# A change to a kernel

A Trainium2 kernel in Tile. Each change is traced through the code before it is run; then its result is given, and at the end why.

## The inputs

From the reference program:

~~~python
D_MODEL = 1024
BATCH = 1
SEQ = 1024
DEPTH = 1
GRID_W = 64
CTX_LEN = 256
N_MIXERS = 4
EPS = 1e-6
N_MOD = 6
FNET_GROUPS = 4
FNET_GROUP_DIM = D_MODEL // FNET_GROUPS
NA_HEADS = 16
NA_HEAD_DIM = D_MODEL // NA_HEADS
NA_WIN_ROWS = 8
NA_WIN_COLS = 16
SG_CHUNK = 128
SG_GROUPS = 4
SG_DIM = D_MODEL
SG_GROUP_DIM = SG_DIM // SG_GROUPS
ATT_HEADS = 16
ATT_KV_HEADS = 4
ATT_GROUP = ATT_HEADS // ATT_KV_HEADS
ATT_HEAD_DIM = D_MODEL // ATT_HEADS
ATT_Q_BLOCK = 128
ROPE_THETA = 10000.0
FFN_DIM = 2816
FFN_CONV = 3
DEPTH_2 = 2
ROPE_BASE = 10000.0
NORM_EPS = 1e-6
MLA_HEADS = D_MODEL // 128
MLA_QK_NOPE = 128
MLA_QK_ROPE = 64
MLA_V_DIM = 128
MLA_Q_LORA = 3 * D_MODEL // 8
MLA_KV_LORA = D_MODEL // 8
ATTN_Q_BLOCK = 128
POOL_WINDOWS = (2, 4, 8, 16)
POOL_GROUPS = len(POOL_WINDOWS)
POOL_GROUP_DIM = D_MODEL // POOL_GROUPS
MIX_A = MLA_HEADS * MLA_V_DIM
MIX_B = POOL_GROUPS * POOL_GROUP_DIM
EVEN_MIX = MIX_A + MIX_B
EVEN_IN = EVEN_SPLITS[-1] + EVEN_MIX
RET_DK = 256
def setup_inputs(seed=0):
    out = dict(first_inputs(seed))
    for name, value in second_inputs(seed + 1).items():
        if name != "x":
            out[name + "_2"] = value
    return out
def setup_inputs(seed=0):
    import zlib
    import numpy as np
    out = dict(_drawn_inputs(seed))
    spreads = {}
    factors = {'b_mod': 3.636,
     'g_norm_mix': 8.0,
     'g_norm_ffn': 6.438,
     'b_ffn_conv': 8.0,
     'a_q_norm_g_2': 8.0,
     'a_kv_norm_g_2': 8.0,
     'a_pool_scale_2': 4.788,
     'r_norm_g_2': 2.993,
     'r_gn_g_2': 6.817}
    for name, (base, spread) in spreads.items():
        noise = np.random.default_rng([zlib.crc32(name.encode()), seed]).standard_normal(out[name].shape)
        drawn = base * np.exp(spread * noise) if base else spread * noise
        out[name] = jnp.asarray(drawn.astype(out[name].dtype))
    for name, factor in factors.items():
        out[name] = (out[name] * factor).astype(out[name].dtype)
    return out
~~~

## The kernel

This version passes the check below. Parts that the changes do not touch are left out, as marked.

~~~python
from contextlib import ExitStack
import numpy as np
import concourse.bass as bass
import concourse.tile as tile
from concourse import mybir
from concourse._compat import with_exitstack
F32 = mybir.dt.float32
F32R = mybir.dt.float32r
I32 = mybir.dt.int32
AF = mybir.ActivationFunctionType
ALU = mybir.AluOpType
AX = mybir.AxisListType
PSUM = bass.MemoryType.PSUM
DRAM = bass.MemoryType.DRAM
P = 128
T = 1024
D = 1024
NT = D // P
# ... lines 19 to 21 left out
FC = 4
class _Stream:
# ... lines 24 to 41 left out
    def _split(self, u):
        while self.nsplit <= min(u, len(self.units) - 1):
            li, c, kt, w = self.units[self.nsplit]
            self._load(li + 1)
            hi, lo = (self.k.wsp.tile([P, 1024], F32R, tag=t, name=t)[:, 0:kt * w]
# ... lines 47 to 50 left out
    def get(self):
        self._split(self.pos + 1)
        self.pos += 1
        return self.ready.pop(self.pos - 1)
class _Kernel:
# ... lines 56 to 58 left out
    def pool(self, name, bufs=1, side=None, space=None, es=None):
        kw = {}
        if space is not None:
            kw["space"] = space
        if side is not None:
            kw["side"] = side
# ... lines 65 to 73 stand in the diff
        if lo_eng is nc.gpsimd:
            nc.gpsimd.tensor_tensor(out=lo, in0=src, in1=hi, op=ALU.subtract)
        else:
            nc.vector.tensor_tensor(out=lo, in0=src, in1=hi, op=ALU.subtract)
    def split_scaled(self, hi, lo, src, scale):
        nc = self.nc
        nc.scalar.activation(out=hi, in_=src, func=AF.Copy, scale=scale)
        nc.vector.scalar_tensor_tensor(out=lo, in0=src, scalar=scale, in1=hi, op0=ALU.mult, op1=ALU.subtract)
    def mm3(self, out, pairs, start=True, stop=True):
        seq = [(wl, xh) for wh, wl, xh, xl in pairs if wl is not None]
        seq += [(wh, xl) for wh, wl, xh, xl in pairs if xl is not None]
        seq += [(wh, xh) for wh, wl, xh, xl in pairs]
        n = len(seq)
        for k, (w, x) in enumerate(seq):
            self.nc.tensor.matmul(out, lhsT=w, rhs=x, start=start and k == 0, stop=stop and k == n - 1)
    def gemm_T(self, ps, w, xh, xl, kmajor=False):
        hi, lo = w
# ... lines 91 to 100 left out
    def rstd_small(self, out, ss, div, n):
        nc = self.nc
        v = self.tiny.tile([P, 8], F32, tag="rs_v", name="rs_v")[:, 0:n]
        t = self.tiny.tile([P, 8], F32, tag="rs_t", name="rs_t")[:, 0:n]
        nc.vector.tensor_scalar(out=v, in0=ss, scalar1=1.0 / div, scalar2=EPS, op0=ALU.mult, op1=ALU.add)
        nc.scalar.activation(out=t, in_=v, func=AF.Sqrt)
        nc.vector.reciprocal(out=out, in_=t)
        nc.vector.tensor_tensor(out=t, in0=out, in1=out, op=ALU.mult)
        nc.vector.tensor_tensor(out=t, in0=t, in1=v, op=ALU.mult)
        nc.vector.tensor_scalar(out=t, in0=t, scalar1=-0.5, scalar2=1.5, op0=ALU.mult, op1=ALU.add)
        nc.vector.tensor_tensor(out=out, in0=out, in1=t, op=ALU.mult)
# ... lines 112 to 126 left out
    def add_sq(self, sumsq, src, pool, first, scale=1.0, eng=None, tag="sq"):
# ... lines 128 to 141 left out
    def padd(self, out, a, b, op=ALU.add):
        self.nc.gpsimd.tensor_tensor(out=out, in0=a, in1=b, op=op)
    def run(self):
# ... lines 145 to 148 left out
        self.ident = self.const.tile([P, P], F32, name="ident")
        self.ones = self.const.tile([P, P], F32, name="ones")
        self.onesR = self.const.tile([P, P], F32R, name="onesR")
# ... lines 152 to 158 stand in the diff
        self.W = _Stream(self)
        self.make_plan()
        self.hes = ExitStack()
        aes = ExitStack()
# ... lines 163 to 167 left out
    def new_hT(self, load=None, sums=()):
        self.hes = ExitStack()
        self.hpool = self.pool("hT", es=self.hes)
        self.sums = [self.hpool.tile([P, T], F32, name=f"sumsq{k}") for k in sums]
        self.hT = [self.hpool.tile([P, T], F32, name=f"hT{n}") for n in range(NT)]
        if load is not None:
            for n in range(NT):
                self.nc.sync.dma_start(out=self.hT[n], in_=load(n))
    def ffn_seq(self):
        chunks = [list(range(f, min(f + FC, NF))) for f in range(0, NF, FC)]
        seq = []
        for ci, ch in enumerate(chunks):
# ... lines 180 to 185 left out
    def make_plan(self):
        i, add = self.i, self.W.add
        chunks, seq = self.ffn_seq()
        for kind, j in seq:
# ... lines 190 to 209 left out
        for hp in range(4):
# ... lines 211 to 213 left out
            add(i["ukvD"][hp], 1, [128])
        for q in range(4):
            add(i["aw_oa"][q], 8, [128, 128])
        for h in range(4):
            add(i["rw_q"][h], 8, [128, 128])
            add(i["rw_k"][h], 8, [128, 128])
            for rd in range(2):
                for q in range(2):
                    add(i["rw_v"][h, q], 1, [1024, 1024])
        for c in range(16):
            if c % 2 == 0:
                add(i["rw_g"][c // 2], 8, [128, 128])
            if c % 4 == 0 and c:
                for q in range(2):
# ... lines 228 to 236 stand in the diff
            w = pool.tile([P, 2, D], F32, tag="ada_w", name="ada_w")
            nc.sync.dma_start(out=w, in_=src[:, 2 * k2:2 * k2 + 2, part * D:(part + 1) * D])
            for e in range(2):
# ... lines 240 to 251 stand in the diff
        abp = self.pool("f_ab", es=res, side="right")
        AH = [abp.tile([P, 514], F32R, name=f"AH{g}") for g in range(4)]
# ... lines 254 to 324 stand in the diff
                self.add_sq(self.sums[0], h, tmp, n == 0)
# ... lines 326 to 338 stand in the diff
        no = psm[0:4, :]
        silu_c = self.silu_c = self.const.tile([P, 8], F32, name="silu_c")
        s1 = sp.tile([P, 8], F32, name="s1")
        sh1 = sp.tile([P, 8], F32, name="sh1")
# ... lines 343 to 471 stand in the diff
            xp = self.pool("u_x", es=es, side="right")
            XH = [xp.tile([P, T], F32R, name=f"uXH{n}") for n in range(NT)]
            XL = [xp.tile([P, T], F32R, name=f"uXL{n}") for n in range(NT)]
            psp = self.pool("u_ps", es=es, bufs=4, space=PSUM)
            s2 = self.tiny.tile([P, 8], F32, name="s2")
            o = VEC_OFF["g_norm_ffn"]
            nc.vector.scalar_tensor_tensor(out=s2, in0=self.mod[:, 32:40], scalar=1.0, in1=self.vec[:, o:o + 8],
                                           op0=ALU.add, op1=ALU.mult)
            with ExitStack() as es2:
                tmp = self.pool("u_n", es=es2, bufs=2)
                ps8 = psp.tile([P, T], F32, tag="mm", name="ps8")
                self.colsum(ps8, self.sums[0])
                r = self.tiny.tile([P, 8], F32, name="r_ffn")
                self.rstd_small(r, ps8[:, 0:8], D, 8)
                R = psp.tile([P, T], F32, tag="mm", name="R")
                Rs = tmp.tile([P, T], F32, name="Rs", bufs=1)
                self.bcast(Rs, r, tmp, R)
                for n in range(NT):
                    t = tmp.tile([P, T], F32, tag="t", name="t")
                    nc.vector.scalar_tensor_tensor(out=t, in0=self.hT[n], scalar=s2[:, n:n + 1], in1=Rs, op0=ALU.mult,
                                                   op1=ALU.mult)
                    sh = self.mod[:, 24 + n:25 + n]
                    nc.scalar.activation(out=XH[n], in_=t, func=AF.Identity, bias=sh)
                    nc.vector.scalar_tensor_tensor(out=XL[n], in0=t, scalar=sh, in1=XH[n], op0=ALU.add,
                                                   op1=ALU.subtract)
            ap = self.pool("u_act", es=es, bufs=FC + 2)
            tmp = self.pool("u_t", es=es, bufs=2)
            chunks, seq = self.ffn_seq()
            acts = {}
            last = len(chunks) - 1
            self.rope_init(es)
            for kind, j in seq:
                if kind == "up":
                    f = j
                    g = psp.tile([P, T], F32, tag="mm", name="g")
                    self.gemm_T(g, self.W.get(), XH, XL, kmajor=f == 0)
                    y = tmp.tile([P, T], F32, tag="y", name="y")
                    nc.scalar.activation(out=y, in_=g, func=AF.Identity, scale=self.v("w_conv1", f), bias=self.v("b_conv", f))
                    nc.vector.scalar_tensor_tensor(out=y[:, 1:T], in0=g[:, 0:T - 1], scalar=self.v("w_conv0", f),
                                                   in1=y[:, 1:T], op0=ALU.mult, op1=ALU.add)
                    nc.vector.scalar_tensor_tensor(out=y[:, 0:T - 1], in0=g[:, 1:T], scalar=self.v("w_conv2", f),
                                                   in1=y[:, 0:T - 1], op0=ALU.mult, op1=ALU.add)
                    v = psp.tile([P, T], F32, tag="mm", name="v")
                    self.gemm_T(v, self.W.get(), XH, XL)
                    sg = tmp.tile([P, T], F32, tag="sg", name="sg")
                    nc.scalar.activation(out=sg, in_=y, func=AF.Silu)
                    nc.vector.tensor_tensor(out=y, in0=sg, in1=v, op=ALU.mult)
                    hi = ap.tile([P, T], F32R, tag="acth", name="acth")
                    lo = ap.tile([P, T], F32R, tag="actl", name="actl")
                    self.split(hi, lo, y)
                    acts[f] = (hi, lo)
                    self.rope_step()
                    continue
                ch = chunks[j]
                ah, al = [acts[f][0] for f in ch], [acts[f][1] for f in ch]
                wide = 256 if len(ch) == FC else 512
                for n in range(NT):
                    if n * P % wide == 0:
                        wh, wl = self.W.get()
                    c = slice(n * P % wide, n * P % wide + P)
                    ps = psp.tile([P, T], F32, tag="mm", name="dn")
                    self.gemm_T(ps, (wh[:, :, c], wl[:, :, c]), ah, al)
                    nc.vector.scalar_tensor_tensor(out=self.hT[n], in0=ps, scalar=self.mod[:, 40 + n:41 + n],
                                                   in1=self.hT[n], op0=ALU.mult, op1=ALU.add)
                    if j == last:
                        self.dump("h2T", self.hT[n], n)
    def rope_init(self, es):
        self.rope_todo = [(k, c) for k in ("a", "r") for c in range(4)]
        self.rope_dram = {(k, f): self.dram.tile([P, T], F32, name=f"rope_{k}{f}") for k in "ar" for f in ("cos", "sin")}
        self.ropep = self.pool("rope", es=es)
    def rope_step(self):
        if not self.rope_todo:
            return
        nc, i = self.nc, self.i
        kind, c = self.rope_todo.pop(0)
        N = 256
        cs = slice(c * N, (c + 1) * N)
        pi_ = self.ropep.tile([P, N], I32, name="pi_")
        pf = self.ropep.tile([P, N], F32, name="pf_")
        ang = self.ropep.tile([P, N], F32, name="ang")
        n = self.ropep.tile([P, N], F32, name="rn")
        nc.sync.dma_start(out=pi_, in_=i["pos"][:, cs].to_broadcast([P, N]))
        nc.vector.tensor_copy(pf, pi_)
        nc.vector.tensor_scalar(out=ang, in0=pf, scalar1=self.v("inv_" + kind), scalar2=None, op0=ALU.mult)
        M = 12582912.0
        C1 = 6.28125
        C2 = 0.00193023681640625
        C3 = float(2 * np.pi - C1 - C2)
        LIM = 3.1415925
        for f, off in (("cos", 0.25), ("sin", 0.0)):
            ts, st = nc.vector.tensor_scalar, nc.vector.scalar_tensor_tensor
            ts(out=n, in0=ang, scalar1=1.0 / (2 * np.pi), scalar2=off, op0=ALU.mult, op1=ALU.add)
            ts(out=n, in0=n, scalar1=M, scalar2=None, op0=ALU.add)
            ts(out=n, in0=n, scalar1=-M, scalar2=None, op0=ALU.add)
            st(out=pf, in0=n, scalar=-C1, in1=ang, op0=ALU.mult, op1=ALU.add)
            st(out=pf, in0=n, scalar=-C2, in1=pf, op0=ALU.mult, op1=ALU.add)
            st(out=pf, in0=n, scalar=-C3, in1=pf, op0=ALU.mult, op1=ALU.add)
            if off:
                ts(out=pf, in0=pf, scalar1=float(np.pi / 2), scalar2=None, op0=ALU.add)
            ts(out=pf, in0=pf, scalar1=LIM, scalar2=-LIM, op0=ALU.min, op1=ALU.max)
            t = self.ropep.tile([P, N], F32, name="trig")
            nc.scalar.activation(out=t, in_=pf, func=AF.Sin)
            if (kind, f) == ("a", "sin"):
                ts(out=t, in0=t, scalar1=self.v("sgn_a"), scalar2=None, op0=ALU.mult)
            nc.gpsimd.dma_start(out=self.rope_dram[kind, f][:, cs], in_=t)
    def layer_a(self):
        nc, i = self.nc, self.i
        self.hx2 = self.dram.tile([NT, P, T], F32, name="hx2")
        self.ga = self.dram.tile([NT, P, T], F32, name="ga")
        self.ya = self.dram.tile([NT, P, T], F32, name="ya")
        xes = ExitStack()
        with ExitStack() as es:
            xp = self.pool("a_x", es=xes, side="right")
            XH = [xp.tile([P, T], F32R, name=f"aXH{n}") for n in range(NT)]
            XL = [xp.tile([P, T], F32R, name=f"aXL{n}") for n in range(NT)]
# ... lines 587 to 589 left out
        for n in range(NT):
            nc.gpsimd.dma_start(out=self.hx2[n], in_=self.hT[n])
            self.dump("x1b", self.hT[n], n)
# ... lines 593 to 599 left out
    def a_gate(self, ps, R, tmp, tag="sg"):
        nc = self.nc
        t = tmp.tile([P, T], F32, tag=tag, name="sg")
# ... lines 603 to 605 left out
    def a_pool(self, es, XH, XL, psp, R):
# ... lines 607 to 611 left out
        tmp = self.pool("a_n", es=ns, bufs=2)
# ... lines 613 to 617 left out
        first = [None]
        def stats():
            r1 = self.tiny.tile([P, 8], F32, name="r1")
            r2 = self.tiny.tile([P, 8], F32, name="r2")
            v2 = self.tiny.tile([P, 8], F32, name="v2")
            ps8 = psp.tile([P, T], F32, tag="mm", name="ps8")
            self.colsum(ps8[:, 0:8], S1)
            self.colsum(ps8[:, 512:520], S2)
            self.rstd_small(r1, ps8[:, 0:8], D, 8)
            nc.vector.tensor_tensor(out=v2, in0=r1, in1=r1, op=ALU.mult)
            nc.vector.tensor_tensor(out=v2, in0=v2, in1=ps8[:, 512:520], op=ALU.mult)
            self.rstd_small(r2, v2, D, 8)
            nc.vector.tensor_tensor(out=r2, in0=r2, in1=r1, op=ALU.mult)
            self.ra = r2
            R1 = tmp.tile([P, T], F32, name="R1", bufs=1)
            ps = psp.tile([P, T], F32, tag="mm", name="bc")
            self.bcast(R, r2, tmp, ps)
            ps = psp.tile([P, T], F32, tag="mm", name="bc")
            self.bcast(R1, r1, tmp, ps)
            for n in range(NT):
                nc.vector.scalar_tensor_tensor(out=self.hT[n], in0=self.hT[n], scalar=self.v("g_final", n), in1=R1,
                                               op0=ALU.mult, op1=ALU.mult)
                self.dump("x1T", self.hT[n], n)
        tp = None
# ... lines 642 to 648 left out
                ps = psp.tile([P, T], F32, tag="mm", name="ob")
                self.gemm_T(ps, (wh[:, :, c], wl[:, :, c]), yh, yl)
                nc.vector.tensor_tensor(out=self.hT[n], in0=ps, in1=self.hT[n], op=ALU.add)
        for g in range(4):
# ... lines 653 to 655 left out
                ps = psp.tile([P, T], F32, tag="mm", name="u")
# ... lines 657 to 665 left out
            for e in range(2):
# ... lines 667 to 670 left out
                prev, lo, hi = u, 0, T + 16
                for l in range(g + 1):
# ... lines 673 to 680 left out
                    prev, lo, hi = s, lo2, hi2
# ... lines 682 to 693 left out
                ps = psp.tile([P, T], F32, tag="mm", name="gb")
# ... lines 695 to 701 left out
                ps = psp.tile([P, T], F32, tag="mm", name="pw")
# ... lines 703 to 713 left out
            ps = psp.tile([P, T], F32, tag="mm", name="ga")
# ... lines 715 to 737 left out
                ps = psp.tile([P, T], F32, tag="mm", name="cq")
# ... lines 739 to 747 left out
            ps = psp.tile([P, T], F32, tag="mm", name="kr")[0:64, :]
# ... lines 749 to 762 left out
            def stats():
                rq = self.tiny.tile([P, 8], F32, name="rq")
                ps8 = psp.tile([P, T], F32, tag="mm", name="ps8")
                self.colsum(ps8[:, 0:8], S1)
                self.colsum(ps8[:, 512:520], S2)
                self.rstd_small(rq, ps8[:, 0:8], 384, 8)
                self.rstd_small(self.rk, ps8[:, 512:520], 128, 8)
                for r, dst in ((rq, self.Rq), (self.rk, self.Rk)):
                    ps = psp.tile([P, T], F32, tag="mm", name="bc")
                    self.bcast(dst, r, tmp, ps)
                self.padd(self.Cq, self.Cq, self.Rq, op=ALU.mult)
                self.padd(self.Sq, self.Sq, self.Rq, op=ALU.mult)
            for n in range(2, 8):
                ps = psp.tile([P, T], F32, tag="mm", name="ga")
# ... lines 777 to 822 left out
                        d[key + "H"] = hp.tile([P, T], F32R, tag=key + "H", name=key + "H")
                        d[key + "L"] = hp.tile([P, T], F32R, tag=key + "L", name=key + "L")
# ... lines 825 to 881 left out
                    sgs[s // 2] = sg = tp.tile([P, 256], F32, tag="sg", name="sg", bufs=3)
# ... lines 883 to 938 left out
                ps = psp.tile([P, T], F32, tag="mm", name="oa")
# ... lines 940 to 948 left out
            ps8 = psp.tile([P, T], F32, tag="mm", name="ps8")
            self.colsum(ps8, self.sums[0])
            self.rstd_small(self.rr, ps8[:, 0:8], D, 8)
            bc = psp.tile([P, T], F32, tag="mm", name="bc")
# ... lines 953 to 1133 left out
        ts, tt = nc.vector.tensor_scalar, nc.vector.tensor_tensor
        ts(out=a, in0=d, scalar1=-1.0, scalar2=None, op0=ALU.mult)
        tt(out=t, in0=a, in1=d, op=ALU.min)
        nc.scalar.activation(out=e, in_=t, func=AF.Exp)
        ts(out=s, in0=e, scalar1=2.0, scalar2=None, op0=ALU.add)
        nc.vector.reciprocal(out=s, in_=s)
        tt(out=s, in0=s, in1=e, op=ALU.mult)
        tt(out=z, in0=s, in1=s, op=ALU.mult)
# ... lines 1142 to 1145 left out
        tt(out=t, in0=t, in1=s, op=ALU.mult)
        ts(out=t, in0=t, scalar1=2.0, scalar2=None, op0=ALU.mult)
        ts(out=a, in0=a, scalar1=0.0, scalar2=None, op0=ALU.max)
        tt(out=t, in0=t, in1=a, op=ALU.add)
        ts(out=lam, in0=t, scalar1=-1.0, scalar2=None, op0=ALU.mult)
# ... lines 1151 to 1163 left out
                ps = psp.tile([P, T], F32, tag="mm", name="rg")
# ... lines 1165 to 1177 left out
                    ps = psp.tile([P, T], F32, tag="mm", name="ro")
# ... lines 1179 to 1188 left out
            ps8 = psp.tile([P, T], F32, tag="mm", name="ps8")
# ... lines 1190 to 1192 left out
            bc = psp.tile([P, T], F32, tag="mm", name="bc")
# ... lines 1194 to 1198 left out
VEC_OFF = {}
# ... lines 1200 to 1251 left out
        VEC_OFF[name] = sum(c.shape[1] for c in cols)
# ... lines 1253 to 1276 left out
    vec("sgn_a", np.tile(np.repeat(np.array([1, -1], np.float32), 32), 2))
# ... lines 1278 to 1282 left out
    kd = np.zeros((256, 1026))
# ... lines 1284 to 1291 left out
    sm = (-1.0) ** np.arange(258)
    sm[257] = 0
# ... lines 1294 to 1296 left out
    ch = np.concatenate([np.cos(tau * ((c * l) % 256) / 256), np.sin(tau * ((c * l) % 256) / 256)], axis=1)
    r["k_ch"] = ch.astype(np.float32).reshape(2, P, 256).transpose(1, 0, 2)
    sg = np.zeros((P, 4, 4), np.float32)
# ... lines 1300 to 1329 left out
~~~

## The check

Each version is built for the chip and then run in the instruction-level simulator with its race detector on. The run must end, and the outputs must be finite and agree with the reference within bounds. A version can fail by a data race, a semaphore race, a deadlock, NaN or inf, wrong values, a read of memory that it has not written, or a refusal by the build. The simulator fills memory that was never written with NaN and refuses most reads of bytes that still belong to an earlier tile. Tile gives a tile its slot at its first write; tiles of one tag take their slots in the order in which the code first writes them, while other ready work may be reordered; a deadlock over slots is found when the kernel is built. The race detector takes semaphore waits and drains, with what follows from them, as order. Queue order serves between TensorE's matmuls and transposes, except in the row-tile case below; on another engine it does not order a compute instruction's write after an earlier compute instruction's read, whatever the distance. It also counts as data races, when nothing orders them, two engines on one PSUM bank and 32-partition quadrant, reads included; two matmuls from different row tiles of one tiling mode into one bank and quadrant; and two Pool instructions in which different Q7 cores both read or both write the same 16 partitions, the cores being counted from each operand's start partition. A wait on an engine's compute instruction covers its earlier compute instructions. Most reads of SBUF or PSUM bytes last written under another tensor's name are refused, padding included.

## Change 1, to the kernel above

~~~diff
--- before.py
+++ after.py
@@ -65,9 +65,9 @@
         if space is not DRAM:
             kw["reuse_waits"] = "tile"
         return (es or self.ctx).enter_context(self.tc.tile_pool(name=name, bufs=bufs, **kw))
-    def v(self, name, j=0):
+    def v(self, name, j=0, n=1):
         o = VEC_OFF[name] + j
-        return self.vec[:, o:o + 1]
+        return self.vec[:, o:o + n]
     def split(self, hi, lo, src, lo_eng=None):
         nc = self.nc
         nc.scalar.copy(hi, src)
@@ -152,7 +152,6 @@
         self.eps = self.const.tile([P, 1], F32, name="eps")
         self.vec = self.const.tile([P, i["vecs"].shape[1]], F32, name="vec")
         self.mod = self.const.tile([P, 48], F32, name="mod")
-        nc.sync.dma_start(out=self.vec, in_=i["vecs"])
         nc.gpsimd.memset(self.ones, 1.0)
         nc.gpsimd.memset(self.eps, EPS)
         nc.vector.tensor_copy(self.onesR, self.ones)
@@ -228,9 +227,9 @@
                     add(i["rw_o"][c // 4 - 1, q], 4, [256, 256])
         for q in range(2):
             add(i["rw_o"][3, q], 4, [256, 256])
-    def ada(self, part, eng, ps):
+    def ada(self, part, eng):
         nc, pool = self.nc, self.adap
-        acc = pool.tile([P, D], F32, tag="ada_acc", name="ada_acc", bufs=1)
+        acc = pool.tile([P, D], F32, tag="ada_acc", name="ada_acc")
         src = self.i["w_mod"].rearrange("(k p) n -> p k n", p=P)
         eng.memset(acc, 0.0)
         for k2 in range(4):
@@ -240,12 +239,12 @@
                 k = 2 * k2 + e
                 eng.scalar_tensor_tensor(out=acc, in0=w[:, e, :], scalar=self.silu_c[:, k:k + 1], in1=acc,
                                          op0=ALU.mult, op1=ALU.add)
-        return part, acc, ps
-    def ada_end(self, h):
-        part, acc, ps = h
+        return part, acc
+    def ada_end(self, h, ps):
+        part, acc = h
         self.colsum(ps, acc)
-        o = VEC_OFF["b_mod"] + part * 8
-        self.nc.vector.tensor_tensor(out=self.mod[:, part * 8:part * 8 + 8], in0=ps, in1=self.vec[:, o:o + 8], op=ALU.add)
+        self.nc.vector.tensor_tensor(out=self.mod[:, part * 8:part * 8 + 8], in0=ps, in1=self.v("b_mod", part * 8, 8),
+                                     op=ALU.add)
     def fourier(self, aes):
         nc, i = self.nc, self.i
         res = ExitStack()
@@ -254,71 +253,78 @@
         AL = [abp.tile([P, 514], F32R, name=f"AL{g}") for g in range(4)]
         BH = [abp.tile([P, 512], F32R, name=f"BH{g}") for g in range(4)]
         BL = [abp.tile([P, 512], F32R, name=f"BL{g}") for g in range(4)]
-        nH = abp.tile([4, 514], F32R, name="nH")
-        nL = abp.tile([4, 514], F32R, name="nL")
+        nS = abp.tile([P, 514], F32R, name="nS")
+        wS = abp.tile([P, D], F32R, name="wS")
+        fr = {}
+        def fw_load(n):
+            fr[n] = [self.fwp.tile([P, 4, 256], F32, tag=k, name=k) for k in ("fr1", "fr2")]
+            for r, k in zip(fr[n], ("fw1", "fw2")):
+                nc.sync.dma_start(out=r, in_=i[k].rearrange("g l n -> l g n")[:, :, n * P:n * P + 256])
+        def fw(n):
+            r1, r2 = fr[n - n % 2]
+            o = (n % 2) * P
+            wt = {}
+            for k, op in (("we", ALU.add), ("wo", ALU.subtract)):
+                f = self.fwp.tile([P, 4, P], F32, tag=k, name=k)
+                hi = self.fwp.tile([P, 4, P], F32R, tag=k + "H", name=k + "H")
+                lo = self.fwp.tile([P, 4, P], F32R, tag=k + "L", name=k + "L")
+                self.padd(f, r1[:, :, o:o + P], r2[:, :, o:o + P], op)
+                self.split(hi, lo, f)
+                wt[k] = [(hi[:, g, :], lo[:, g, :]) for g in range(4)]
+            return wt
         with ExitStack() as es:
-            self.dft(es, AH, AL, BH, BL, nH, nL)
+            self.dft(es, AH, AL, BH, BL, nS, wS)
         self.wraw = self.pool("wraw", bufs=2)
         self.wsp = self.pool("wsp", bufs=2)
         with ExitStack() as es:
             psp = self.pool("f_ps3", es=es, bufs=2, space=PSUM)
             psa = psp.tile([P, 32], F32, name="ada_ps", bufs=1)
-            es_h = ExitStack()
-            self.new_hT(lambda n: i["xT"][n * P:(n + 1) * P, :], (0,))
+            self.new_hT(None, (0,))
+            self.fwp = self.pool("f_w", es=es, bufs=2)
             tmp = self.pool("f_t3", es=es, bufs=2)
-            w128H, w128L = (tmp.tile([4, D], F32R, name=k, bufs=1) for k in ("w128H", "w128L"))
-            w = tmp.tile([4, D], F32, tag="w128", name="w128", bufs=1)
-            nc.sync.dma_start(out=w, in_=i["fw128"])
-            self.split(w128H, w128L, w)
-            hnd = [None]
-            def fw(n):
-                if n % 2 == 0:
-                    self.fr = [tmp.tile([P, 4, 256], F32, tag=k, name=k) for k in ("fr1", "fr2")]
-                    for r, k in zip(self.fr, ("fw1", "fw2")):
-                        nc.sync.dma_start(out=r, in_=i[k].rearrange("g l n -> l g n")[:, :, n * P:n * P + 256])
-                r1, r2 = self.fr
-                o = (n % 2) * P
-                wt = {}
-                for k, sg in (("we", ALU.add), ("wo", ALU.subtract)):
-                    f = tmp.tile([P, 4, P], F32, tag=k, name=k)
-                    hi = tmp.tile([P, 4, P], F32R, tag=k + "H", name=k + "H")
-                    lo = tmp.tile([P, 4, P], F32R, tag=k + "L", name=k + "L")
-                    self.padd(f, r1[:, :, o:o + P], r2[:, :, o:o + P], sg)
-                    self.split(hi, lo, f, nc.gpsimd)
-                    wt[k] = [(hi[:, g, :], lo[:, g, :]) for g in range(4)]
-                return wt
+            fw_load(0)
+            nc.sync.dma_start(out=self.hT[0], in_=i["xT"][0:P, :])
+            nc.sync.dma_start(out=self.hT[1], in_=i["xT"][P:2 * P, :])
             nxt = fw(0)
-            self.ada_end(self.ada(2, nc.vector, psa[:, 0:8]))
+            h2 = self.ada(2, nc.vector)
+            h3 = self.ada(3, nc.vector)
+            fw_load(2)
+            for n in range(2, NT):
+                nc.sync.dma_start(out=self.hT[n], in_=i["xT"][n * P:(n + 1) * P, :])
+            self.ada_end(h2, psa[:, 0:8])
+            self.ada_end(h3, psa[:, 8:16])
             for n in range(NT):
                 s = slice(n * P, (n + 1) * P)
                 wt = nxt
-                if n + 1 < NT:
-                    nxt = fw(n + 1)
-                if n in (3, 5, 7):
-                    self.ada_end(hnd[0])
-                if n in (1, 3, 5):
-                    hnd[0] = self.ada(3 + n // 2, nc.vector, psa[:, 8 + 4 * (n - 1):16 + 4 * (n - 1)])
                 b = psp.tile([P, 512], F32, tag="b3", name="b3")
                 e = psp.tile([P, 512], F32, tag="e", name="e")
                 od = psp.tile([P, 512], F32, tag="od", name="od")
                 self.mm3(b, [(*wt["wo"][g], BH[g], BL[g]) for g in range(4)])
-                self.mm3(e[:, 0:258], [(*wt["we"][g], AH[g][:, 0:258], AL[g][:, 0:258]) for g in range(4)]
-                         + [(w128H[:, s], w128L[:, s], nH[:, 0:258], nL[:, 0:258])])
-                self.mm3(od[:, 0:256], [(*wt["we"][g], AH[g][:, 258:514], AL[g][:, 258:514]) for g in range(4)]
-                         + [(w128H[:, s], w128L[:, s], nH[:, 258:514], nL[:, 258:514])])
+                for dst, c in ((e[:, 0:258], slice(0, 258)), (od[:, 0:256], slice(258, 514))):
+                    nc.tensor.matmul(dst, lhsT=wS[:, s], rhs=nS[:, c], start=True, stop=False)
+                    self.mm3(dst, [(*wt["we"][g], AH[g][:, c], AL[g][:, c]) for g in range(4)], start=False)
+                if n + 1 < NT:
+                    nxt = fw(n + 1)
+                if n % 2 == 0 and n + 4 < NT:
+                    fw_load(n + 4)
+                if n == 2:
+                    h4 = self.ada(4, nc.vector)
+                if n == 6:
+                    self.ada_end(h4, psa[:, 16:24])
                 gt1 = self.mod[:, 16 + n:17 + n]
                 bs = tmp.tile([P, 514], F32, tag="bs", name="bs")
-                nc.vector.memset(bs[:, 256:257], 0.0)
-                nc.scalar.activation(out=bs[:, 0:256], in_=b[:, 0:256], func=AF.Copy, scale=gt1)
-                nc.scalar.activation(out=bs[:, 257:513], in_=b[:, 256:512], func=AF.Copy, scale=gt1)
+                es_ = tmp.tile([P, 514], F32, tag="es", name="es")
+                nc.gpsimd.memset(bs[:, 256:257], 0.0)
+                cp = lambda d, s_: nc.scalar.activation(out=d, in_=s_, func=AF.Copy, scale=gt1)
+                cp(bs[:, 0:256], b[:, 0:256])
+                cp(bs[:, 257:513], b[:, 256:512])
+                cp(es_[:, 0:257], e[:, 0:257])
+                cp(es_[:, 257:513], od[:, 0:256])
                 sub = tmp.tile([P, 513], F32, tag="sub", name="sub")
                 add = tmp.tile([P, 513], F32, tag="add", name="add")
                 h = self.hT[n]
-                for dst, op in ((sub, ALU.subtract), (add, ALU.add)):
-                    nc.vector.scalar_tensor_tensor(out=dst[:, 0:257], in0=e[:, 0:257], scalar=gt1, in1=bs[:, 0:257],
-                                                   op0=ALU.mult, op1=op)
-                    nc.vector.scalar_tensor_tensor(out=dst[:, 257:513], in0=od[:, 0:256], scalar=gt1,
-                                                   in1=bs[:, 257:513], op0=ALU.mult, op1=op)
+                nc.vector.tensor_tensor(out=sub, in0=es_[:, 0:513], in1=bs[:, 0:513], op=ALU.subtract)
+                self.padd(add, es_[:, 0:513], bs[:, 0:513])
                 for hs, ap in ((h[:, 0:513:2], sub[:, 0:257]), (h[:, 1:512:2], sub[:, 257:513]),
                                (h[:, 1022:513:-2], add[:, 1:256]), (h[:, 1023:512:-2], add[:, 257:513])):
                     nc.vector.tensor_tensor(out=hs, in0=ap, in1=hs, op=ALU.add)
@@ -326,13 +332,12 @@
                 self.dump("h1T", h, n)
         res.close()
         aes.close()
-    def dft(self, es, AH, AL, BH, BL, nH, nL):
+    def dft(self, es, AH, AL, BH, BL, nS, wS):
         nc, i = self.nc, self.i
         kp = self.pool("f_k", es=es)
         sp = self.pool("f_s", es=es)
         tp = self.pool("f_t", es=es, bufs=2)
         hp = self.pool("f_h", es=es, bufs=2)
-        pqp = self.pool("f_pq", es=es, bufs=2)
         psp = self.pool("f_ps", es=es, bufs=2, space=PSUM)
         psm = psp.tile([P, 512], F32, name="psm", bufs=1)
         ne = psp.tile([4, 512], F32, name="ne", bufs=1)
@@ -343,129 +348,119 @@
         ss = sp.tile([P, 8], F32, name="ss")
         rx = sp.tile([P, 8], F32, name="rx")
         xf = sp.tile([P, 4, 2, D], F32, name="xf")
+        kd = kp.tile([P, 2, 1026], F32, name="kd")
+        ch = kp.tile([P, 2, 256], F32, name="ch")
+        sgnc = kp.tile([P, 4, 4], F32, name="sgnc")
+        sgnm = kp.tile([1, 258], F32, name="sgnm")
+        w128 = kp.tile([4, D], F32, name="w128")
         for tt in range(2):
             for q in range(4):
                 nc.sync.dma_start(out=xf[:, q, tt, :], in_=i["xf"][q, tt * P:(tt + 1) * P, :])
-        kdH = kp.tile([P, 2, 1026], F32R, name="kdH")
-        kdL = kp.tile([P, 2, 1026], F32R, name="kdL")
-        chH = kp.tile([P, 2, 256], F32R, name="chH")
-        chL = kp.tile([P, 2, 256], F32R, name="chL")
-        sgnc = kp.tile([P, 4, 4], F32R, name="sgnc")
-        sgnm = kp.tile([1, 258], F32R, name="sgnm")
-        junk = [tp.tile([P, 1026], F32, tag="kd", name="junk", bufs=3)]
-        kds = []
+            if tt == 0:
+                nc.sync.dma_start(out=self.vec, in_=i["vecs"])
         for tt in range(2):
-            kd = tp.tile([P, 1026], F32, tag="kd", name="kd", bufs=3)
-            nc.sync.dma_start(out=kd, in_=i["k_dft"][:, tt, :])
-            kds.append(kd)
-        ch = kp.tile([P, 2, 256], F32, name="ch")
+            nc.sync.dma_start(out=kd[:, tt, :], in_=i["k_dft"][:, tt, :])
+        nc.sync.dma_start(out=sgnm, in_=i["k_sgnm"])
         nc.sync.dma_start(out=ch, in_=i["k_ch"])
-        sg = kp.tile([P, 4, 4], F32, name="sg")
-        nc.sync.dma_start(out=sg, in_=i["k_sgnc"])
-        sm = kp.tile([1, 258], F32, name="sm")
-        nc.sync.dma_start(out=sm, in_=i["k_sgnm"])
-        nc.sync.dma_start(out=self.ident, in_=i["k_ident"])
-        o = VEC_OFF["c"]
-        nc.scalar.activation(out=silu_c, in_=self.vec[:, o:o + 8], func=AF.Silu)
-        for tt in range(2):
+        nc.sync.dma_start(out=sgnc, in_=i["k_sgnc"])
+        nc.gpsimd.memset(nS.bitcast(F32), 0.0)
+        nc.gpsimd.memset(wS.bitcast(F32), 0.0)
+        junk = tp.tile([P, D], F32, name="junk", bufs=1)
+        F = [{k: hp.tile([P, 2, 512], F32, tag=k, name=k) for k in ("Pe", "Po", "Qe", "Qo")} for _ in range(2)]
+        W0 = [None, None]
+        def stats(tt):
             for q in range(4):
                 c = 4 * tt + q
-                nc.scalar.activation(out=junk[0][:, 0:D], in_=xf[:, q, tt, :], func=AF.Square, accum_out=ss[:, c:c + 1])
-        self.rstd_small(rx, ss, D, 8)
-        for tt in range(2):
-            self.split(kdH[:, tt, :], kdL[:, tt, :], kds[tt], nc.gpsimd)
-        self.split(chH, chL, ch, nc.gpsimd)
-        nc.scalar.copy(sgnc, sg)
-        nc.scalar.copy(sgnm, sm)
-        names = ("Pe", "Po", "Qe", "Qo")
+                nc.scalar.activation(out=junk, in_=xf[:, q, tt, :], func=AF.Square, accum_out=ss[:, c:c + 1])
+            self.rstd_small(rx[:, 4 * tt:4 * tt + 4], ss[:, 4 * tt:4 * tt + 4], D, 4)
+        def fold(c, tt):
+            cs = slice(c * 512, c * 512 + 512)
+            a, b, cc, d = (xf[:, q, tt, cs] for q in range(4))
+            ra, rb, rc, rd = (rx[:, 4 * tt + q:4 * tt + q + 1] for q in range(4))
+            nc.scalar.activation(out=a, in_=a, func=AF.Copy, scale=ra)
+            nc.scalar.activation(out=b, in_=b, func=AF.Copy, scale=rb)
+            u, w, mp, mq = (tp.tile([P, 512], F32, tag=t, name=t, bufs=3 if t == "w" else 2) for t in ("u", "w", "mp", "mq"))
+            st = nc.vector.scalar_tensor_tensor
+            st(out=u, in0=cc, scalar=rc, in1=a, op0=ALU.mult, op1=ALU.add)
+            st(out=w, in0=d, scalar=rd, in1=b, op0=ALU.mult, op1=ALU.add)
+            st(out=mp, in0=cc, scalar=rc, in1=a, op0=ALU.mult, op1=ALU.subtract)
+            st(out=mq, in0=d, scalar=rd, in1=b, op0=ALU.mult, op1=ALU.subtract)
+            f = {k: F[c][k][:, tt, :] for k in F[c]}
+            self.padd(f["Qe"], u, w, ALU.subtract)
+            self.padd(f["Qo"], mp, mq, ALU.add)
+            if tt == 0:
+                m = self.v("mask0")
+                W0[c] = w
+                st(out=f["Pe"], in0=w, scalar=m, in1=u, op0=ALU.mult, op1=ALU.add)
+                st(out=f["Po"], in0=mq, scalar=m, in1=mp, op0=ALU.mult, op1=ALU.subtract)
+                nc.scalar.copy(f["Qo"][0:1, :], mq[0:1, :])
+            else:
+                nc.vector.tensor_tensor(out=f["Pe"], in0=u, in1=w, op=ALU.add)
+                nc.vector.tensor_tensor(out=f["Po"], in0=mq, in1=mp, op=ALU.subtract)
+        stats(0)
+        fold(0, 0)
+        stats(1)
+        nc.scalar.activation(out=silu_c, in_=self.v("c", 0, 8), func=AF.Silu)
+        fold(0, 1)
+        h1 = self.ada(1, nc.vector)
+        self.ada_end(h1, psm[:, 264:272])
+        nc.vector.scalar_tensor_tensor(out=s1, in0=self.mod[:, 8:16], scalar=1.0, in1=self.v("g_norm_mix", 0, 8),
+                                       op0=ALU.add, op1=ALU.mult)
+        nc.sync.dma_start(out=w128, in_=i["fw128"])
+        nc.sync.dma_start(out=self.ident, in_=i["k_ident"])
+        h0 = self.ada(0, nc.vector)
+        self.ada_end(h0, psm[:, 272:280])
+        nc.vector.tensor_scalar(out=sh1, in0=self.mod[:, 0:8], scalar1=2.0, scalar2=None, op0=ALU.mult)
+        fold(1, 0)
+        fold(1, 1)
+        self.split(wS[0:4, :], wS[64:68, :], w128)
+        nc.scalar.copy(wS[32:36, :], w128)
         sl = {"Pe": slice(0, 258), "Po": slice(258, 514), "Qe": slice(514, 770), "Qo": slice(770, 1026)}
-        ca = [(chH[:, j, 0:P], chL[:, j, 0:P]) for j in range(2)]
-        cb = [(chH[:, j, P:2 * P], chL[:, j, P:2 * P]) for j in range(2)]
-        folds = {g: self.fold(g, xf, rx, tp, hp, names) for g in range(2)}
-        had = [self.ada(1, nc.vector, psm[:, 264:272])]
-        self.ada_end(had[0])
-        self.ada_end(self.ada(0, nc.vector, psm[:, 272:280]))
-        first = True
-        for g in range(4):
-            H, L, w0H, w0L = folds.pop(g)
-            pqs = []
-            for n in (2 * g, 2 * g + 1):
-                s = slice((n % 2) * P, (n % 2 + 1) * P)
-                pe = psp.tile([P, 512], F32, tag="pe", name="pe")
-                po = psp.tile([P, 512], F32, tag="po", name="po")
-                qq = psp.tile([P, 512], F32, tag="qq", name="qq")
-                for dst, k in ((pe[:, 0:258], "Pe"), (po[:, 0:256], "Po"), (qq[:, 0:256], "Qe"), (qq[:, 256:512], "Qo")):
-                    pairs = [(H[k][:, tt, s], L[k][:, tt, s], kdH[:, tt, sl[k]], kdL[:, tt, sl[k]]) for tt in range(2)]
-                    if k == "Pe":
-                        pairs = [(w0H[:, s], w0L[:, s], sgnm, None)] + pairs
-                    self.mm3(dst, pairs)
-                pqs.append((pe, po, qq))
-            if g + 2 < 4:
-                folds[g + 2] = self.fold(g + 2, xf, rx, tp, hp, names)
-            if first:
-                first = False
-                o = VEC_OFF["g_norm_mix"]
-                nc.vector.scalar_tensor_tensor(out=s1, in0=self.mod[:, 8:16], scalar=1.0, in1=self.vec[:, o:o + 8],
-                                               op0=ALU.add, op1=ALU.mult)
-                nc.vector.tensor_scalar(out=sh1, in0=self.mod[:, 0:8], scalar1=2.0, scalar2=None, op0=ALU.mult)
-            pq = []
-            for n, (pe, po, qq) in zip((2 * g, 2 * g + 1), pqs):
-                pf = tp.tile([P, 514], F32, tag="pf", name="pf")
-                qf = tp.tile([P, 512], F32, tag="qf", name="qf")
-                nc.scalar.activation(out=pf[:, 0:258], in_=pe[:, 0:258], func=AF.Copy, scale=s1[:, n:n + 1])
-                nc.scalar.activation(out=pf[:, 258:514], in_=po[:, 0:256], func=AF.Copy, scale=s1[:, n:n + 1])
-                nc.vector.tensor_tensor(out=pf[:, 0:1], in0=pf[:, 0:1], in1=sh1[:, n:n + 1], op=ALU.add)
-                nc.scalar.activation(out=qf, in_=qq, func=AF.Copy, scale=s1[:, n:n + 1])
-                PH, PL = (pqp.tile([P, 514], F32R, tag=k, name=k) for k in ("PH", "PL"))
-                QH, QL = (pqp.tile([P, 512], F32R, tag=k, name=k) for k in ("QH", "QL"))
-                self.split(PH, PL, pf)
-                self.split(QH, QL, qf)
-                pq.append((PH, PL, QH, QL))
+        def seq(n):
+            c, s = n // 4, slice(n % 4 * P, n % 4 * P + P)
+            pe = psp.tile([P, 512], F32, tag="pe", name="pe")
+            po = psp.tile([P, 512], F32, tag="po", name="po")
+            qq = psp.tile([P, 512], F32, tag="qq", name="qq")
+            for dst, k in ((pe[:, 0:258], "Pe"), (po[:, 0:256], "Po"), (qq[:, 0:256], "Qe"), (qq[:, 256:512], "Qo")):
+                for tt in range(2):
+                    nc.tensor.matmul(dst, lhsT=F[c][k][:, tt, s], rhs=kd[:, tt, sl[k]], start=tt == 0,
+                                     stop=tt == 1 and k != "Pe")
+                if k == "Pe":
+                    nc.tensor.matmul(dst, lhsT=W0[c][0:1, s], rhs=sgnm, start=False, stop=True)
+            pf = tp.tile([P, 514], F32, tag="pf", name="pf", bufs=3)
+            qf = tp.tile([P, 512], F32, tag="qf", name="qf", bufs=3)
+            nc.scalar.activation(out=pf[:, 0:258], in_=pe[:, 0:258], func=AF.Copy, scale=s1[:, n:n + 1])
+            nc.scalar.activation(out=pf[:, 258:514], in_=po[:, 0:256], func=AF.Copy, scale=s1[:, n:n + 1])
+            nc.vector.tensor_tensor(out=pf[:, 0:1], in0=pf[:, 0:1], in1=sh1[:, n:n + 1], op=ALU.add)
+            nc.scalar.activation(out=qf, in_=qq, func=AF.Copy, scale=s1[:, n:n + 1])
+            return pf, qf
+        def chan(g, pq):
             ae = psp.tile([P, 512], F32, tag="pe", name="ae")
             ao = psp.tile([P, 512], F32, tag="po", name="ao")
             b = psp.tile([P, 512], F32, tag="qq", name="b")
-            self.mm3(ae[:, 0:258], [(*ca[j], pq[j][0][:, 0:258], pq[j][1][:, 0:258]) for j in range(2)])
-            self.mm3(ao[:, 0:256], [(*ca[j], pq[j][0][:, 258:514], pq[j][1][:, 258:514]) for j in range(2)])
-            self.mm3(b, [(*cb[j], pq[j][2], pq[j][3]) for j in range(2)])
+            mm = nc.tensor.matmul
             sc = sgnc[:, g, :]
-            self.mm3(ne[:, 0:258], [(sc, None, t[0][:, 0:258], t[1][:, 0:258]) for t in pq], start=g == 0, stop=g == 3)
-            self.mm3(no[:, 0:256], [(sc, None, t[0][:, 258:514], t[1][:, 258:514]) for t in pq], start=g == 0, stop=g == 3)
+            for j in range(2):
+                f = dict(start=j == 0, stop=j == 1)
+                mm(ae[:, 0:258], lhsT=ch[:, j, 0:P], rhs=pq[j][0][:, 0:258], **f)
+                mm(ao[:, 0:256], lhsT=ch[:, j, 0:P], rhs=pq[j][0][:, 258:514], **f)
+                mm(b, lhsT=ch[:, j, P:2 * P], rhs=pq[j][1], **f)
+                f = dict(start=g == 0 and j == 0, stop=g == 3 and j == 1)
+                mm(ne[:, 0:258], lhsT=sc, rhs=pq[j][0][:, 0:258], **f)
+                mm(no[:, 0:256], lhsT=sc, rhs=pq[j][0][:, 258:514], **f)
             self.split(AH[g][:, 0:258], AL[g][:, 0:258], ae[:, 0:258])
             self.split(AH[g][:, 258:514], AL[g][:, 258:514], ao[:, 0:256])
             self.split(BH[g], BL[g], b)
-        self.split(nH[:, 0:258], nL[:, 0:258], ne[:, 0:258])
-        self.split(nH[:, 258:514], nL[:, 258:514], no[:, 0:256])
-    def fold(self, g, xf, rx, tp, hp, names):
-        nc = self.nc
-        HC = 256
-        cs = slice(g * HC, (g + 1) * HC)
-        H = {k: hp.tile([P, 2, HC], F32R, tag=k + "H", name=k + "H") for k in names}
-        L = {k: hp.tile([P, 2, HC], F32R, tag=k + "L", name=k + "L") for k in names}
-        w0H = hp.tile([1, HC], F32R, tag="w0H", name="w0H")
-        w0L = hp.tile([1, HC], F32R, tag="w0L", name="w0L")
-        mask = self.v("mask0")
-        u, w, mp, mq = (tp.tile([P, 2, HC], F32, tag=t, name=t, bufs=1) for t in ("u", "w", "mp", "mq"))
-        f = {k: tp.tile([P, 2, HC], F32, tag=k, name=k, bufs=1) for k in names}
-        st = nc.vector.scalar_tensor_tensor
-        for tt in range(2):
-            a, b, c, d = (xf[:, q, tt, cs] for q in range(4))
-            ra, rb, rc, rd = (rx[:, 4 * tt + q:4 * tt + q + 1] for q in range(4))
-            nc.scalar.activation(out=a, in_=a, func=AF.Copy, scale=ra)
-            nc.scalar.activation(out=b, in_=b, func=AF.Copy, scale=rb)
-            st(out=u[:, tt, :], in0=c, scalar=rc, in1=a, op0=ALU.mult, op1=ALU.add)
-            st(out=w[:, tt, :], in0=d, scalar=rd, in1=b, op0=ALU.mult, op1=ALU.add)
-            st(out=mp[:, tt, :], in0=c, scalar=rc, in1=a, op0=ALU.mult, op1=ALU.subtract)
-            st(out=mq[:, tt, :], in0=d, scalar=rd, in1=b, op0=ALU.mult, op1=ALU.subtract)
-        tt_ = nc.vector.tensor_tensor
-        tt_(out=f["Qe"], in0=u, in1=w, op=ALU.subtract)
-        for t, m in ((0, mask), (1, 1.0)):
-            st(out=f["Pe"][:, t, :], in0=w[:, t, :], scalar=m, in1=u[:, t, :], op0=ALU.mult, op1=ALU.add)
-            st(out=f["Po"][:, t, :], in0=mq[:, t, :], scalar=m, in1=mp[:, t, :], op0=ALU.mult, op1=ALU.subtract)
-            st(out=f["Qo"][:, t, :], in0=mp[:, t, :], scalar=m, in1=mq[:, t, :], op0=ALU.mult, op1=ALU.add)
-        self.split(w0H, w0L, w[0:1, 0, :])
-        for k in names:
-            self.split(H[k], L[k], f[k])
-        return H, L, w0H, w0L
+        prev = None
+        for g in range(4):
+            pq = [seq(2 * g), seq(2 * g + 1)]
+            if prev:
+                chan(g - 1, prev)
+            prev = pq
+        chan(3, prev)
+        for ps, c in ((ne[:, 0:258], slice(0, 258)), (no[:, 0:256], slice(258, 514))):
+            self.split(nS[0:4, c], nS[32:36, c], ps)
+            nc.scalar.copy(nS[64:68, c], ps)
     def ffn(self):
         nc, i = self.nc, self.i
         with ExitStack() as es:
~~~

### Trace

1. The diff, hunk by hunk.
 - `v` gains a width `n`.
 - The DMA into `self.vec` leaves `run`.
 - `ada` no longer takes `ps`. `ada_acc` loses `bufs=1`. `ada_end(h, ps)` receives the PSUM slice.
 - `fourier`: `nH`/`nL` become `nS [P,514]` and `wS [P,1024]`. `fw_load`/`fw` use a pool `f_w`. The sequence of `ada` parts is rewritten. `es_` is added, and `add` is formed on Pool.
 - `dft`: plain F32 matmuls replace the splits. The folds go by (column half, `tt`), with `pf`/`qf` at `bufs=3` and `w` at `bufs=3`. `stats`, `seq` and `chan` are new.

2. `self.vec`: who writes it before its first read? `if tt == 0: nc.sync.dma_start(out=self.vec, in_=i["vecs"])` stands in `dft` before `self.v("mask0")`, `self.v("c", 0, 8)` and the `ada_end` reads. No printed line between `run` and that point reads it. Lines 163 to 167 are left out and are not judged. The width is right too: `o:o + 8` for `n=8`.

3. Fold algebra at `tt == 0`. The old form was `Qo = mp*mask + mq`. The new one is `mp + mq`, with row 0 replaced by `mq[0:1]`, which is equal if the mask is 0 in row 0 and 1 elsewhere. `Pe`, `Po` and `Qe` keep their signs. The Pool write of `Qo` and the ACT copy over row 0 touch the same tile, so Tile's access tracking orders them.

4. Slots of `w`. First writes go w(0,0), w(0,1), w(1,0), w(1,1), with three slots. W0[0] holds slot 0 until `seq(3)` and W0[1] holds slot 2. w(0,1) is finished after its fold, so w(1,1) takes slot 1. The four `F` tags have two slots and exactly two tiles each.

5. `pf` has three slots, yet `seq(2)` and `seq(3)` come before `chan(0)`. Is that a cycle? pf0, pf1 and pf2 fill the slots, and pf3 needs pf0, which the matmuls of `chan(0)` release. Those need `ae`, the fifth tile of tag `pe`. pe2 takes pe0's slot and pe3 takes pe1's. `ae` takes pe2's slot, free once pf2 is copied. `po` and `qq` behave alike. The first write of pe3 does not depend on pf3, so TensorE reaches `chan(0)`, pf0 is released and pf3 follows. In the middle trip pf4 takes pf1's slot, pf5 waits for `chan(1)`, and `ae1` takes pe4's slot. The last call, `chan(3)`, has no later `seq` in front of it. No cycle appears.

6. PSUM banks in `dft`: three tags times two, plus `psm` and `ne`, is eight banks. `no = psm[0:4, :]` shares a bank with columns 264 to 280. The Trainium skill's PSUM page says that a group's first matmul clears the bits of the whole bank on its quadrants, not the data. Both `ada_end` calls precede `chan(0)` in the code, so no open sum is cut. `ne` and `no` lie in different banks, so their interleaved groups keep their bits.

7. `nS`/`wS`: rows 0 to 3 give hi by hi, 32 to 35 hi of `w` by lo of `n`, and 64 to 67 lo by hi. The remaining rows are zeroed by the two `bitcast(F32)` memsets, before the partial writes. The split's two inputs both start at partition 0, and only its output starts at 32 or 64. Does a builder check object to an F32R matmul operand zeroed as F32? The Trainium skill does not say.

8. `fw`: `fw_load(0)`, `fw_load(2)`, then at n=0 `fw(1)` comes before `fw_load(4)`, so slot 0 is finished with. n=2 loads 6, whose columns 768 to 1024 fit. `wt` has two slots for n and n+1. `bs` and `es_` are written over 0 to 513 in full before `sub` and `add` read them.

9. Which columns of `self.mod` get written? `ada_end` writes `part * 8:part * 8 + 8`. The old loop ran `self.ada(3 + n // 2, ...)` for n = 1, 3, 5, that is parts 3, 4, 5, after 1 and 0 in `dft` and 2 before the loop: all 48 columns. The new code calls `self.ada(1`, `self.ada(0`, `self.ada(2`, `self.ada(3` and, at n == 2, `self.ada(4`. n == 6 ends `h4`. No call for part 5 remains.

10. Could part 5 be made elsewhere? `self.mod` is a `const` tile with no memset in the printed lines. The printed body of `ffn` has no `ada` call, and the `fourier` loop's one line outside the diff is the `add_sq` call. Lines 163 to 167 are unchanged, and the old code already made part 5 in the loop. Nothing printed writes columns 40 to 47.

11. Are they read? In `ffn`, every `down` step runs `nc.vector.scalar_tensor_tensor(out=self.hT[n], in0=ps, scalar=self.mod[:, 40 + n:41 + n], ...)`. For n = 0 that is column 40, bytes 160 to 163 of the tile in each partition, never written. The build need not object, since the tile as a whole has writers. In the simulator these bytes hold NaN, and `ps * NaN + hT` makes every `hT` tile NaN. Parts 2, 3 and 4 serve `gt1`, `sh` and `s2` correctly.

12. Weighing: the missing part 5 is certain on every schedule and is met at the first `down` step. The bitcast memset and the unsummable space remain lesser doubts at the build. The forecast is a read of never-written `self.mod` columns; NaN in `hT` would be its consequence, so the read itself ranks first.

Verdict before the run: it reads memory that it has not written, or goes out of bounds (chance of passing: 4 in 100).

### Result

The version read memory that it had not written, or went out of bounds.

~~~text
RuntimeError: Attempt to read data for sbuf tensor mod_70 (id: 11) accessed memory that's uninitialized
~~~

## Trying a fix

Steps 9 to 11 already found this fault. The message's `mod_70` is the tile `self.mod`; with part 5 never made, columns 40 to 47 stay unwritten until `ffn` reads `self.mod[:, 40 + n:41 + n]`. The repair supplies that part, using the idle `psa[:, 24:32]`.

~~~diff
--- before.py
+++ after.py
@@ -310,6 +310,9 @@
                 if n == 2:
                     h4 = self.ada(4, nc.vector)
+                if n == 4:
+                    self.ada_end(h4, psa[:, 16:24])
+                    h5 = self.ada(5, nc.vector)
                 if n == 6:
-                    self.ada_end(h4, psa[:, 16:24])
+                    self.ada_end(h5, psa[:, 24:32])
                 gt1 = self.mod[:, 16 + n:17 + n]
                 bs = tmp.tile([P, 514], F32, tag="bs", name="bs")
~~~

Parts 0 to 5 now fill all 48 columns before `ffn`. Ending `h4` before part 5 starts leaves one accumulator live in the loop, and `psa` already has 32 columns, so neither SBUF nor PSUM grows. The `ada_w` tiles use the same slots while `aes` is open. The remaining risk is a fault in later code or a race that the early stop hid; the patch itself repeats the old loop's pattern. Chance of passing: 88 in 100.

The patched version passed the check.

The pass confirms that columns 40 to 47 are now written before `ffn` reads them; the patched version was not run on a chip. The patch cures the fault and keeps the rest of the change. In the code, part 4 now ends at n == 4, not n == 6. Ending both parts at n == 6 is another possible place, untested. That `aes` holds the `ada_w` slots is a guess at left-out lines.

## Why change 1 failed

The rule is the check's: most reads of SBUF or PSUM bytes that were never written are refused, and a tile that is written in part is covered only in the written part. Before the change, `self.ada(3 + n // 2, ...)` at n = 1, 3 and 5 protected the read, because its last call made part 5. The message does not name the reading instruction; the `hT` update at n = 0 is the likely one.

By the code a chip would be harmed: `hT` would be updated with a gate of leftover bytes (not run).

The trace in hindsight. The forecast was right, and steps 9 to 11 decided it. Step 10 leaned on lines left out of `run`, and the message agrees with its reading of them. Step 3 was conditional, since the `mask0` definition is not printed; the patched version passes with that fold untouched. The simulator was reached, so neither the `bitcast(F32)` memsets nor space stopped the build, which settles the doubts of steps 7 and 12. The NaN in `hT` was not seen, because the read was refused first. The run of the patched version showed no second fault.

To carry over. When a change rewrites the sequence of calls that fill slices of one tile, list every slice index before and after and match it against every later reader of that tile, including readers in functions that the diff does not touch.
